# A change to a kernel

A Trainium2 kernel in raw Bass. Each change is traced through the code before it is run; then its result is given, and at the end why.

## The inputs

From the reference program:

~~~python
D_MODEL = 1024
BATCH = 1
SEQ = 256
DEPTH = 1
MIX_WIDTH = D_MODEL
S5_WIDTH = D_MODEL // 4
S5_GROUP_DIM = 16
S5_GROUPS = S5_WIDTH // S5_GROUP_DIM
S5_STATE = 64
SSD_INNER = MIX_WIDTH - S5_WIDTH
SSD_HEAD_DIM = 64
SSD_HEADS = SSD_INNER // SSD_HEAD_DIM
SSD_GROUPS = 4
SSD_HPG = SSD_HEADS // SSD_GROUPS
SSD_STATE = 128
SSD_CONV = 4
SSD_CHUNK = 128
SSD_CONV_DIM = SSD_INNER + 2 * SSD_GROUPS * SSD_STATE
IN_COLS = S5_WIDTH + SSD_INNER + SSD_CONV_DIM + SSD_HEADS
MEM_LEN = 256
XA_HEADS = 4
XA_HEAD_DIM = D_MODEL // XA_HEADS
D_FF = 256 * ((8 * D_MODEL // 3 + 255) // 256)
FFN_CONV = 3
NORM_EPS = 1e-6
DEPTH_2 = 2
N_MIXERS = 3
ROPE_THETA = 500000.0
BLOCK = 128
NEG_INF = -1e30
SWA_HEADS = 16
SWA_KV_HEADS = 4
SWA_HEAD_DIM = D_MODEL // SWA_HEADS
SWA_GROUP = SWA_HEADS // SWA_KV_HEADS
SWA_WINDOW = 128
SWA_ROT = SWA_HEAD_DIM // 4
RWKV_HEAD_DIM = 64
RWKV_HEADS = D_MODEL // RWKV_HEAD_DIM
RWKV_DECAY_LORA = 64
RWKV_A_LORA = 64
RWKV_GATE_LORA = 160
def setup_inputs(seed=0):
    out = dict(first_inputs(seed))
    for name, value in second_inputs(seed + 1).items():
        if name != "x":
            out[name + "_2"] = value
    return out
def setup_inputs(seed=0):
    import zlib
    import numpy as np
    out = dict(_drawn_inputs(seed))
    spreads = {}
    factors = {'s5_lambda_re': 200.0,
     's5_lambda_im': 3.067,
     's5_log_dt': 3.193,
     's5_b_re': 4.183,
     's5_b_im': 4.206,
     's5_c_re': 4.318,
     's5_c_im': 4.279,
     'ssd_conv_b': 3.603,
     'ssd_d': 4.634,
     'ssd_norm_w': 2.705,
     'xa_norm_w': 8.0,
     'mem_norm_w': 8.0,
     'ffn_norm_w': 3.228,
     'ffn_conv_b': 8.0,
     'swa_q_gain_2': 7.111,
     'swa_k_gain_2': 7.47,
     'swa_sinks_2': 8.0,
     'rwkv_w1_2': 4.171,
     'rwkv_w2_2': 4.148,
     'rwkv_lnx_b_2': 24.393,
     'ffn_conv_b_2': 3.328,
     'rwkv_lnx_w_2': 3.202}
    for name, (base, spread) in spreads.items():
        noise = np.random.default_rng([zlib.crc32(name.encode()), seed]).standard_normal(out[name].shape)
        drawn = base * np.exp(spread * noise) if base else spread * noise
        out[name] = __import__('jax').numpy.asarray(drawn.astype(out[name].dtype))
    for name, factor in factors.items():
        out[name] = (out[name] * factor).astype(out[name].dtype)
    return out
~~~

## The kernel

This version passes the check below. Parts that the changes do not touch are left out, as marked.

~~~python
import math
from contextlib import ExitStack
import concourse.bass as bass
import numpy as np
from concourse import mybir
D = 1024
T = 256
P = 128
TT = T // P
KB = D // P
S5_W, S5_TILES = 256, 8
INNER, HEADS, GROUPS = 768, 12, 4
# ... lines 13 to 15 left out
FB = 22
# ... lines 17 to 23 left out
RING = 3
CHUNKS = [("w_in", 6), ("xa_k", 2), ("xa_v", 2), ("w_out", 2), ("xa_q", 2), ("xa_o", 2),
          ("up0", 11), ("down0", 6), ("qkv", 3), ("swa_o", 2), ("up1", 11), ("down1", 6),
          ("rw_k_a", 1), ("lora1", 1), ("lora2", 1), ("rw_k_b", 1), ("rw_r", 2), ("rw_v", 2), ("rw_o", 2),
          ("up2", 11), ("down2", 6)]
FIRST_CHUNK, _n = {}, 0
for _name, _count in CHUNKS:
    FIRST_CHUNK[_name] = _n
    _n += _count
N_CHUNKS = _n
BANKS = 8
LEVELS = 6
STEPS = [(0, 0), (1, 0), (0, 1), (1, 1)]
# ... lines 37 to 54 stand in the diff
    return G["s5_bu_a"] + j if j < 4 else G["s5_bu_b"] + j - 4
def memory_group(name, i):
# ... lines 57 to 61 left out
def norm_group(norm, tt):
    return G[f"tx_{norm}_" + "ab"[1 - tt if norm == "ffn2" else tt]]
def key_products(j, src, half_pair):
    half = half_pair // 2
    return [(f"ab{j}{src}{half}{pp}", 1, "pair") for pp in range(2)]
def levels_of(j, lv):
    out = []
    for h in HALVES:
        out += [(f"yl{j}{lv}{h}", 1, "pair"), (f"tt{j}{lv}{h}", 1, "pair")] if lv else []
    return out + [(f"tl{j}{lv}{h}", 1, "pair") for h in HALVES]
def tail_groups(j, piece):
    return [(f"{piece}{j}{h}", 1, "pair" if piece[0] == "u" else 6 + h) for h in HALVES]
GATE_AT = {(3, 4): 1, (3, 5): 0}
TAIL_AT = {0: "xs", 1: "u1", 2: "x2", 3: "u2", 4: "ys", 5: "ss"}
def core_pieces(j, lv):
# ... lines 77 to 81 left out
    if (j, lv) in KEYS_AT:
        out += [("bk%d%d" % KEYS_AT[j, lv], 1, "pair")]
    if lv >= 4 and j + 1 < len(STEPS):
        out += key_products(j + 1, 0, 2 * (lv - 4))
    if (j, lv) in GATE_AT:
        out += [("gate%d" % GATE_AT[j, lv], 1, "pair")]
    if (j, lv) == (0, 2):
        out += [("tx_bonus", 1, 7)]
    if (j, lv) == (3, 5):
        out += [("ty1", 1, "pair")]
    return out
def _groups():
    out = [("tx_mix", 4), ("xbc", 7), ("tx_mem", 4), ("u", 1), ("dt", 1), ("s5_bu_a", 4, 0, 1, 2, 3), ("z", 4, 4, 5, 6, 7),
# ... lines 95 to 111 stand in the diff
    for j in range(len(STEPS)):
        for lv in range(LEVELS):
            out += levels_of(j, lv)
            out += core_pieces(j, lv)
        out += [(f"tf{j}{h}", 1, "pair") for h in HALVES]
# ... lines 117 to 123 stand in the diff
    first, bank_of, earlier, read_at = {}, [], [], []
# ... lines 125 to 135 stand in the diff
                banks = [kind[i]]
            reads[banks[0]] += 1
            earlier.append(sorted({users[b] for b in banks if b in users}))
            read_at.append((banks[0], reads[banks[0]]))
            for b in banks:
                users[b] = len(bank_of)
            bank_of.append(banks[0])
    return first, bank_of, earlier, read_at
G, BANK_OF, EARLIER, READ_AT = place_groups()
def chunk_last_group():
    last = {}
    def put(name, ends):
        for i, e in enumerate(ends):
            last[FIRST_CHUNK[name] + i] = e
    x = G["xbc"]
    put("w_in", [x + 1, x + 3, x + 5, G["dt"], G["z"] + 1, G["z"] + 3])
    for name in ("xa_k", "xa_v"):
        put(name, [memory_group(name, 1), memory_group(name, 3)])
    for name in ("xa_q", "rw_v"):
        put(name, [G[name] + 1, G[name] + 3])
    put("rw_r", [rw_group("rw_r", 1), rw_group("rw_r", 3)])
    for name in ("rw_k_a", "rw_k_b"):
        put(name, [G[name] + 1])
    for name, n in (("w_out", 2), ("xa_o", 2), ("swa_o", 2), ("rw_o", 2), ("qkv", 3)):
# ... lines 160 to 166 stand in the diff
CHUNK_LAST = chunk_last_group()
LENT = {FIRST_CHUNK["rw_o"]: G["ys21"], FIRST_CHUNK["rw_o"] + 1: G["ys21"], FIRST_CHUNK["up2"]: G["u231"]}
COLS = [("mix_norm", 8), ("lam_re", 8), ("lam_im", 8), ("log_dt", 8), ("s5_d", 2),
        ("conv_w", 4 * CONVB), ("conv_b", CONVB), ("ssd_norm", XB), ("xa_norm", 8), ("mem_norm", 8),
        ("ffn_norm0", 8), ("ffn_norm1", 8), ("ffn_norm2", 8), ("tok_norm0", 8), ("tok_norm1", 8),
        ("fcw0", 3 * FB), ("fcb0", FB), ("fcw1", 6 * FB), ("fcb1", 2 * FB),
        ("fcw2", 6 * FB), ("fcb2", 2 * FB),
# ... lines 174 to 185 left out
N_ROWS = _n
# ... lines 187 to 206 left out
    for fb in range(KB):
# ... lines 208 to 251 left out
def lay_out(i):
# ... lines 253 to 298 left out
    rows = np.concatenate([i["ssd_dt_bias"][0], i["ssd_a_log"][0], i["ssd_d"][0],
# ... lines 300 to 333 left out
def build(nc, io):
    ctx = ExitStack()
    with ctx:
        def sb(name, n, dt=F32):
            return ctx.enter_context(nc.sbuf_tensor(name, [P, n], dt))
        def sem(name):
            return ctx.enter_context(nc.semaphore(name))
# ... lines 341 to 353 left out
        rows = sb("rows", N_ROWS)
        small = sb("small", 900)
        ARENA = 30720
        arena = sb("arena", ARENA)
# ... lines 358 to 375 left out
        def row(name, n, k=0):
            return rows[:, ROW[name] + k:ROW[name] + k + n]
        ident = c_("ident", P)
        psum_full = sem("psum_full")
        bank_read = [sem(f"bank{i}_read") for i in range(BANKS)]
        chunk_in = [sem(f"chunk_in{i}") for i in range(RING)]
        def bank_sem(n):
            return bank_read[BANK_OF[n]]
        def when_read(n):
            return bank_read[READ_AT[n][0]], READ_AT[n][1]
        in_x = [sem(f"in_x{tt}") for tt in range(TT)]
        first_columns_in = sem("first_columns_in")
        down_chunk_used = sem("down_chunk_used")
# ... lines 389 to 400 left out
        s5_gelu_in = sem("s5_gelu_in")
        y_gated = sem("y_gated")
# ... lines 403 to 408 stand in the diff
        y_centred = sem("y_centred")
        y_normalised = sem("y_normalised")
# ... lines 411 to 476 left out
        def b_(n, width=512):
            return bank[BANK_OF[n]][:, 0:width]
# ... lines 479 to 517 left out
        qT = qT.rearrange("p (k t) -> p k t", k=KB)
        oT = oT.rearrange("p (k t) -> p k t", k=KB)
# ... lines 520 to 525 stand in the diff
        qkv = qkv.rearrange("p (t d) -> p t d", t=TT)
        w_sq = w_sq.rearrange("p (t d) -> p t d", t=TT)
# ... lines 528 to 530 left out
        slot = [arena[:, 2048 * i:2048 * i + 2048] for i in range(15)]
# ... lines 532 to 534 left out
        r_AR5 = [arena[:, 4096 + 4096 * d:8192 + 4096 * d].rearrange("p (k i a t) -> p k i a t", k=KB, i=TT, a=2)
# ... lines 536 to 544 left out
        whole = [slice(0, P - 1), slice(P - 1, T)]
# ... lines 546 to 587 left out
        r_mid = [mx[:, 16 * d:16 * d + 16] for d in range(2)]
        r_bon = tiny(32)
# ... lines 590 to 595 stand in the diff
        @block.sync
        def _(sync):
            for tt in range(TT):
                sync.wait_ge(in_x[tt], 16)
            first, first_src = [ap.rearrange("p (k c) -> p k c", k=KB) for ap in (ring[:, 0, :], io["wall"][0, :, :])]
            sync.dma_start(first[:, :, 0:256], first_src[:, :, 0:256]).then_inc(first_columns_in, 16)
            sync.dma_start(first[:, :, 256:512], first_src[:, :, 256:512]).then_inc(chunk_in[0], 16)
            for n in range(1, N_CHUNKS):
                if n == RING:
                    sync.dma_start(memraw, io["mem_tok"].rearrange("p (t d) -> p t d", t=TT)).then_inc(in_mem, 16)
                if n == FIRST_CHUNK["rw_o"]:
                    sync.wait_ge(psum_full, G["ab2011"] + 1)
                    sync.dma_start(gate_w, io["wall"][FIRST_CHUNK["lora2"], :, 2 * D:4 * D]).then_inc(in_gate, 16)
                    sync.wait_ge(psum_full, G["ab3011"] + 1)
                    for i in range(2):
                        sync.dma_start(lnx[:, i * D:(i + 1) * D], io["wide"][1 + i:2 + i, :].to_broadcast([P, D])).then_inc(in_lnx, 16)
                if n >= RING:
                    before = n - RING
                    if n in LENT:
                        sync.wait_ge(psum_full, LENT[n] + 1)
                    elif CHUNK_LAST[before] is not None:
# ... lines 617 to 624 stand in the diff
            steps = [0]
            def step(instruction):
                steps[0] += 1
                instruction.then_inc(act_step, 1)
            def settle():
                act.wait_ge(act_step, steps[0])
            A = nc.scalar.activation
            for tt in range(TT):
                act.dma_start(x[:, tt, :], io["x_tok"][:, tt * D:(tt + 1) * D]).then_inc(in_x[tt], 16)
            act.dma_start(cst[:, :], io["cst"]).then_inc(in_cst, 16)
            act.dma_start(prm[:, :], io["prm"]).then_inc(in_prm, 16)
            def square(k, tt, c, src, junk):
# ... lines 637 to 644 stand in the diff
                act.wait_ge(in_x[tt], 16)
                for c in range(2):
# ... lines 647 to 660 left out
            for i in range(7):
# ... lines 662 to 669 left out
                if i == 1:
                    for loaded, dst, src in ((in_rows, rows[:, :], io["rows"].to_broadcast([P, N_ROWS])),
# ... lines 672 to 682 left out
            A(uT, b_(G["u"]), ACT.Copy).then_inc(bank_sem(G["u"]), 1)
# ... lines 684 to 697 left out
            for i in range(2):
                act.wait_ge(psum_full, G["cb"] + i + 1)
                A(cb[:, i * 512:i * 512 + 512], b_(G["cb"] + i), ACT.Copy).then_inc(bank_sem(G["cb"] + i), 1)
            for q in range(3):
# ... lines 702 to 704 left out
                A(out, b_(n).rearrange("p (f t c) -> p f t c", f=2, t=TT), ACT.Copy).then_inc(bank_sem(n), 1)
            act.wait_ge(psum_full, G["b_tok"] + 1)
            A(btok, b_(G["b_tok"]), ACT.Copy).then_inc(bank_sem(G["b_tok"]), 1)
            def memory_values(i):
# ... lines 709 to 711 left out
                A(v_xa[:, tt, c * 512:c * 512 + 512], b_(n), ACT.Copy).then_inc(bank_sem(n), 1)
# ... lines 713 to 717 left out
            for i in range(4):
                n = memory_group("xa_k", i)
                act.wait_ge(psum_full, n + 1)
                A(kT[:, 2 * i:2 * i + 2, :], b3(n, 2, T), ACT.Copy).then_inc(bank_sem(n), 1)
# ... lines 722 to 725 left out
            for q in range(2):
                n = G["state"] + q
                act.wait_ge(psum_full, n + 1)
                A(prevT[:, 384 * q:384 * q + 384], b_(n, 384), ACT.Copy).then_inc(bank_sem(n), 1)
# ... lines 730 to 746 left out
            for i in range(4):
                n = G["xa_q"] + i
                act.wait_ge(psum_full, n + 1)
                A(qT[:, 2 * i:2 * i + 2, :], b3(n, 2, T), ACT.Copy).then_inc(bank_sem(n), 1)
# ... lines 751 to 758 left out
            for h in range(XA_H):
                n = G[f"xa_t{h}"]
                act.wait_ge(psum_full, n + 1)
                A(pT_xa[:, (h % 2) * 512:(h % 2) * 512 + 512], b_(n), ACT.Copy).then_inc(bank_sem(n), 1)
                n = G[f"xa_ov{h}"]
                act.wait_ge(psum_full, n + 1)
                A(oT[:, 2 * h:2 * h + 2, :], b3(n, 2, T), ACT.Copy).then_inc(bank_sem(n), 1)
            for tt in range(TT):
                squares_of_x(3, tt, "xa_o")
            act.wait_ge(psum_full, norm_group("ffn0", 1) + 1 + 1)
            act.dma_start(fnw, io["wide"][0:1, :].to_broadcast([P, D])).then_inc(in_fnw, 16)
            act.dma_start(swc, io["swc"]).then_inc(in_swc, 16)
            def ffn(i, value_conv):
                for c in range(11):
# ... lines 773 to 775 left out
                    nb_ = FB if i == 0 else 2 * FB
                    act.wait_ge(psum_full, n + 1)
                    if c >= 2:
                        act.wait_ge(act_ready, at - 1)
                    for j in range(2):
                        fb = 2 * c + j
                        ins = A(f_acc[:, (c % 2) * 512 + j * T:][:, :T], b_(n)[:, j * T:(j + 1) * T], ACT.Identity,
                                scale=col(f"fcw{i}", tap * nb_ + fb), bias=col(f"fcb{i}", fb))
                    ins.then_inc(gate_tap, 1)
                    if value_conv:
                        act.wait_ge(psum_full, n + 1 + 1)
                        for j in range(2):
                            fb = FB + 2 * c + j
                            ins = A(f_val[:, (c % 2) * 512 + j * T:][:, :T], b_(n + 1)[:, j * T:(j + 1) * T],
                                    ACT.Identity, scale=col(f"fcw{i}", tap * nb_ + fb), bias=col(f"fcb{i}", fb))
                        ins.then_inc(value_tap, 1)
# ... lines 792 to 797 stand in the diff
                for c in range(2):
                    square(5, tt, c, x, xn[:, tt, :])
            def qkv_out(tt, c):
                n = tile_group("qkv", tt, c)
                act.wait_ge(psum_full, n + 1)
                if c == 0:
                    A(qkv[:, tt, :].rearrange("p (m n) -> p m n", n=256)[:, 0:6:5, :], b3(n, 2, 256), ACT.Copy)
                    A(w_sq[:, tt, 0:256], b_(n, 256), ACT.Square).then_inc(bank_sem(n), 1)
                else:
                    at = slice(512 * c - 256, 512 * c + 256)
                    A(qkv[:, tt, at], b_(n), ACT.Copy)
# ... lines 809 to 826 left out
            def window_columns(u):
                n = G[f"sw_t{u}"]
                act.wait_ge(psum_full, n + 1)
                A(w_pT[:, (u % 4) * 1024:][:, :1024].rearrange("p (b n) -> p b n", b=2), pair_(n), ACT.Copy).then_inc(bank_sem(n), 1)
            def window_out(q):
                n = G[f"sw_ov{q}"]
                act.wait_ge(psum_full, n + 1)
                A(w_oT[:, 2 * q:2 * q + 2, :], b3(n, 2, T), ACT.Copy).then_inc(bank_sem(n), 1)
# ... lines 835 to 844 left out
            for tt in range(TT):
                squares_of_x(6, tt, "swa_o")
# ... lines 847 to 852 stand in the diff
                n = rw_group("rw_k", i)
                act.wait_ge(psum_full, n + 1)
                A(r_kT3[:, 2 * i:2 * i + 2, :], b3(n, 2, T), ACT.Copy)
# ... lines 856 to 879 left out
            def receptance_out(i):
                n = rw_group("rw_r", i)
                act.wait_ge(psum_full, n + 1)
                A(three(r_rT)[:, 2 * i:2 * i + 2, :], b3(n, 2, T), ACT.Copy).then_inc(bank_sem(n), 1)
            act.wait_ge(masks_made, 1)
            keys_out(0)
            for i in range(2):
                n = G["lora_w"] + i
                act.wait_ge(psum_full, n + 1)
                A(r_low[:, i * T:(i + 1) * T], b_(n, T), (ACT.Tanh, ACT.Copy)[i]).then_inc(bank_sem(n), 1)
# ... lines 890 to 912 left out
            for i in range(4):
# ... lines 914 to 916 left out
                A(r_vt[:, tt, c * 512:c * 512 + 512], b_(n), ACT.Copy).then_inc(bank_sem(n), 1)
            def evict_pair(dst, n):
                act.wait_ge(psum_full, n + 1)
                A(dst, quads_(n), ACT.Copy).then_inc(bank_sem(n), 1)
            def evict_turned(dst, n):
                act.wait_ge(psum_full, n + 1)
                A(dst, turned_(n), ACT.Copy).then_inc(bank_sem(n), 1)
# ... lines 924 to 927 left out
            def tail(j, piece):
                d = STEPS[j][0]
                for h in HALVES:
                    n = G[f"{piece}{j}{h}"]
                    act.wait_ge(psum_full, n + 1)
                    if piece[0] == "x":
                        A(Xb[h], b_(n), ACT.Copy).then_inc(bank_sem(n), 1)
                    else:
                        low = (piece == "u1") == (d == 0)
                        at = slice(0, HD) if low else slice(HD, P)
                        A(Ub[h][at].rearrange("p (b n) -> p b n", b=2), pair_(n)[at, :, 0:256], ACT.Copy).then_inc(bank_sem(n), 1)
            def y_tokens(tt):
                n = G[f"ty{tt}"]
                act.wait_ge(psum_full, n + 1)
                A(r_yt[:, tt, :].rearrange("p (b n) -> p b n", b=2), pair_(n), ACT.Copy).then_inc(bank_sem(n), 1)
            def y_columns(tt):
                for q in range(2):
                    n = G[f"tx_y{tt}"] + q
                    act.wait_ge(psum_full, n + 1)
                    A(r_oT[:, 4 * q:4 * q + 4, tt * P:(tt + 1) * P], b3(n, 4, P), ACT.Copy).then_inc(bank_sem(n), 1)
            for j in range(len(STEPS)):
                for lv in range(LEVELS):
# ... lines 950 to 952 left out
                    if (j, lv) in KEYS_AT:
# ... lines 954 to 958 left out
                        A(out, pair_(n).rearrange("p a (k c) -> p a k c", k=4), ACT.Copy).then_inc(bank_sem(n), 1)
                    if (j, lv) in GATE_AT:
# ... lines 961 to 963 left out
                        A(gate_t[:, tt * D:(tt + 1) * D].rearrange("p (b n) -> p b n", b=2), pair_(n), ACT.Copy).then_inc(bank_sem(n), 1)
# ... lines 965 to 968 left out
            for tt in (1, 0):
                act.wait_ge(y_centred, 2 - tt)
                A(gn_sq[:, tt * D:(tt + 1) * D], r_yt[:, tt, :], ACT.Square).then_inc(gn_square, 1)
# ... lines 972 to 975 left out
                if tt == 1:
                    y_tokens(0)
# ... lines 978 to 985 stand in the diff
            act.wait_ge(out_done, 16 * 2 * TT)
        @block.tensor
        def _(pe):
            mm = nc.tensor.matmul
            def free(n):
                for before in EARLIER[n]:
                    pe.wait_ge(*when_read(before))
            def chunk(name, i=0):
                n = FIRST_CHUNK[name] + i
                pe.wait_ge(chunk_in[n % RING], 16 * (n // RING + 1))
                return w(name, i)
# ... lines 997 to 1021 left out
            def features_after_norm(k, norm, name, xT):
                wc = chunk(name)
                order = (1, 0) if norm == "ffn2" else (0, 1)
                for tt in order:
                    if tt == order[1]:
                        norm_transposes(k, tt, norm_group(norm, tt), xn)
                    for q in range(2):
                        pe.wait_ge(*when_read(norm_group(norm, tt) + q))
# ... lines 1030 to 1190 left out
                    n = tile_group("w_out", tt, c)
# ... lines 1192 to 1203 left out
            for h in range(XA_H):
                n = G[f"xa_s{h}"]
                free(n)
                pe.wait_ge(*when_read(G["xa_q"] + h))
# ... lines 1208 to 1229 left out
            tokens_to_norm("xa_o", oT, 3, "ffn0")
            def ffn(i, k, after):
                features_after_norm(k, f"ffn{i}", f"up{i}", h_mid)
                for c in range(1, 11):
                    wc = chunk(f"up{i}", c)
# ... lines 1235 to 1263 stand in the diff
            def turn_heads(n, c0):
                free(n)
# ... lines 1266 to 1270 left out
            def last_heads(blocks):
                n, wc = tile_group("qkv", 1, 2), chunk("qkv", 2)
# ... lines 1273 to 1278 left out
            for q in range(2):
                pe.wait_ge(*when_read(norm_group("swa", 0) + q))
            for c in (0, 1):
                heads_of_tile(0, c)
            norm_transposes(5, 1, norm_group("swa", 1), xn)
            for q in range(2):
                pe.wait_ge(*when_read(norm_group("swa", 1) + q))
# ... lines 1286 to 1450 left out
            def tile_of(j):
                d, order = STEPS[j]
# ... lines 1453 to 1473 left out
            def turn(n, blocks_):
# ... lines 1475 to 1513 left out
            def x_start(j, h):
                d, order = STEPS[j]
# ... lines 1516 to 1531 left out
            def block_solve(j, h, piece):
                first = STEPS[j][0]
# ... lines 1534 to 1545 left out
            def x_finish(j, h):
                first = STEPS[j][0]
# ... lines 1548 to 1557 left out
            def y_out(j, h):
                d, order = STEPS[j]
# ... lines 1560 to 1678 left out
        def _(dve):
            steps = [0]
            def step(instruction):
                steps[0] += 1
                instruction.then_inc(dve_step, 1)
            def settle():
                dve.wait_ge(dve_step, steps[0])
# ... lines 1686 to 1689 left out
            def do(instruction):
                step(instruction)
                settle()
# ... lines 1693 to 1700 left out
            def residual(name, tt):
                for c in range(2):
                    n = tile_group(name, tt, c)
# ... lines 1704 to 1709 stand in the diff
                    normalise(k, tt, x, xn)
                    transposed(tt, norm_group(norm, tt), h_mid, gain)
# ... lines 1712 to 1728 left out
            halves = [col("conv_w", 0, 4 * CONVB), col("conv_b", 0, CONVB), col("fcw0", 0, 3 * FB), col("fcb0", 0, FB),
                      col("w0", 0, 16)]
            for i in (1, 2):
                halves += [col(f"fcw{i}", t * 2 * FB, FB) for t in range(3)] + [col(f"fcb{i}", 0, FB)]
# ... lines 1733 to 1805 left out
            stt(wi, wi, -1.0, t0, ALU.mult, ALU.subtract).then_inc(s5_cw, 1)
# ... lines 1807 to 1821 left out
            for j in range(S5_TILES):
# ... lines 1823 to 1845 left out
                if j == 6:
# ... lines 1847 to 1850 left out
                    tt_(dec, acs[:, 24:48], acs[:, 0:24], ALU.subtract).then_inc(acs_sub, 1)
# ... lines 1852 to 1952 left out
            def ffn(i):
                nb_ = FB if i == 0 else 2 * FB
                shifts = [(1, 1), (2, 0)] if i == 0 else [(1, 0), (-1, 2)]
                def taps(n, acc, first_fb):
                    for m, (s, tap) in enumerate(shifts):
# ... lines 1958 to 1964 left out
                        if m == 0:
                            settle()
                    ins.then_inc(bank_sem(n), 1)
                def finish(c):
                    at = 11 * i + c
                    acc, th, val = (f[:, (c % 2) * 512:][:, :512] for f in (f_acc, f_th, f_val))
# ... lines 1971 to 1973 left out
                    out = actT[:, 2 * c:2 * c + 2, :].rearrange("p k t -> p (k t)")
                    if i == 0:
# ... lines 1976 to 1978 left out
                        dve.wait_ge(*when_read(n + 1))
                        V.tensor_copy(mx[:, 0:1], mhalf).then_inc(act_ready, 1)
# ... lines 1981 to 1986 stand in the diff
                    taps(n, f_acc[:, (c % 2) * 512:][:, :512], 2 * c)
                    if i:
                        dve.wait_ge(value_tap, 11 * (i - 1) + c + 1)
# ... lines 1990 to 2000 stand in the diff
                normalise(5, tt, x, xn)
                transposed(tt, norm_group("swa", tt), h_mid, "tok_norm0")
# ... lines 2003 to 2005 left out
            def head_norms(tt, h0, count):
                for c in ((0, 1) if h0 == 0 else (2,)):
                    dve.wait_ge(*when_read(tile_group("qkv", tt, c)))
                part, root = qss[:, 20 * tt + h0:][:, :count], qrs[:, 20 * tt + h0:][:, :count]
                do(V.tensor_reduce(part, h64b(w_sq[:, tt, HD * h0:][:, :HD * count]), AX, ALU.add))
                do(ts_(part, part, 1 / HD, EPS, ALU.mult, ALU.add))
                do(newton_root(root, part, qrt[:, 0:count]))
                qk = h64b(qkv[:, tt, HD * h0:][:, :HD * count])
# ... lines 2014 to 2017 left out
                do(tt_(qk[:, keys:count, 0:rot], qk[:, keys:count, 0:rot], tiled(row("q_gain", rot), count - keys), ALU.mult))
                x1, x2 = qk[:, :, 0:HALF_ROT], qk[:, :, HALF_ROT:rot]
                cos_ = tiled(swc[:, SWC["cos"] + tt * HALF_ROT:][:, :HALF_ROT], count)
                sin_ = tiled(swc[:, SWC["sin"] + tt * HALF_ROT:][:, :HALF_ROT], count)
                t = [w_rope[:, m * 160:][:, :HALF_ROT * count].rearrange("p (h c) -> p h c", h=count) for m in range(4)]
                for m, (a, b) in enumerate(((x1, cos_), (x2, sin_), (x2, cos_), (x1, sin_))):
                    step(tt_(t[m], a, b, ALU.mult))
                settle()
                step(tt_(x1, t[0], t[1], ALU.subtract))
# ... lines 2027 to 2033 left out
            def window_max(u):
# ... lines 2035 to 2041 left out
                tt_(dsk[:, at], nb[:, at], sink_neg[:, at], ALU.subtract).then_inc(sw_max, 1)
# ... lines 2043 to 2069 left out
            settle()
# ... lines 2071 to 2073 left out
            def difference(part):
                at, half = whole[part // 2], slice(4 * (part % 2), 4 * (part % 2) + 4)
                before, after = slice(at.start, at.stop), slice(at.start + 2, at.stop + 2)
                do(tt_(x_diff[:, half, at], hT[:, half, before], hT[:, half, after], ALU.add))
                stt(x_diff[:, half, at], x_diff[:, half, at], 0.5, h_mid[:, half, at], ALU.mult, ALU.subtract).then_inc(diff_ready, 1)
                dve.wait_ge(diff_ready, part + 1)
            def mix(k, dst, blocks, at=slice(0, T)):
                for kb in blocks:
                    ins = stt(dst[:, kb, at], x_diff[:, kb, at], col("mu", 8 * k + kb), h_mid[:, kb, at], ALU.mult, ALU.add)
# ... lines 2083 to 2096 stand in the diff
            transposed(1, norm_group("rw", 1), h_mid, "tok_norm1")
            for q in range(2):
                dve.wait_ge(*when_read(norm_group("rw", 1) + q))
# ... lines 2100 to 2116 left out
            settle()
# ... lines 2118 to 2127 left out
            for d in range(2):
# ... lines 2129 to 2136 left out
                tt_(flat, flat, spread(r_mid[d], P), ALU.subtract).then_inc(cum_done, 1)
# ... lines 2138 to 2146 left out
            def decayed_keys(d):
# ... lines 2148 to 2152 left out
                before = 1 if d else -1
# ... lines 2154 to 2222 left out
            def y_sum(j, h):
                d, order = STEPS[j]
# ... lines 2225 to 2254 left out
            def group_norm(tt):
# ... lines 2256 to 2262 left out
                tt_(y16, y16, spread(mean, HD), ALU.subtract).then_inc(y_centred, 1)
# ... lines 2264 to 2273 left out
            dve.wait_ge(masks_made, 1)
# ... lines 2275 to 2308 left out
                y_sum(3, h)
            group_norm(0)
# ... lines 2311 to 2317 stand in the diff
            def step(instruction):
                steps[0] += 1
                instruction.then_inc(pool_step, 1)
            def settle():
                pool.wait_ge(pool_step, steps[0])
            g = nc.gpsimd
            def do(instruction):
                step(instruction)
                settle()
            def inverse_root(out, src, n, count, eps, name):
                do(g.tensor_scalar(src, src, 1 / count, eps, ALU.mult, ALU.add))
# ... lines 2329 to 2371 left out
            for j in range(S5_TILES):
# ... lines 2373 to 2380 left out
                m(Ei[:, j, :], sq1[:, T:2 * T], sq2[:, 0:T], ALU.subtract).then_inc(s5_h, 1)
# ... lines 2382 to 2389 left out
            g.tensor_copy(masks[:, :], masks_in).then_inc(masks_made, 1)
# ... lines 2391 to 2419 left out
def kernel(**inputs):
# ... lines 2421 to 2425 left out
    for name, a in arrays.items():
        io[name] = nc.dram_tensor(f"in_{name}", a.shape, mybir.dt.from_np(a.dtype), kind="ExternalInput").ap()
    io["y"] = nc.dram_tensor("out_y", (T, D), F32, kind="ExternalOutput").ap()
# ... lines 2429 to 2431 left out
~~~

## The check

Each version is built for the chip and then run in the instruction-level simulator with its race detector on. The run must end, and the outputs must be finite and agree with the reference within bounds. A version can fail by a data race, a semaphore race, a deadlock, NaN or inf, wrong values, a read of memory that it has not written, or a refusal by the build. The simulator fills memory that was never written with NaN and refuses most reads of bytes that still belong to an earlier tile.

## Change 1, to the kernel above

~~~diff
--- before.py
+++ after.py
@@ -37,18 +37,27 @@
 HALVES = (0, 1)
 SIDE = (slice(0, HD), slice(HD, P))
 KEYS_AT = {(0, 4): (0, 0), (0, 5): (0, 1), (2, 0): (1, 0), (2, 1): (1, 1)}
-def then_norm(name, first, norm):
-    return [(name + "_a", first), (f"tx_{norm}_a", 2), (name + "_b", 4 - first), (f"tx_{norm}_b", 2)]
+def then_norm(name, norm):
+    return [(name + "_a", 3), (f"tx_{norm}_a", 2), (name + "_b", 1), (f"tx_{norm}_b", 2)]
+DOWN_PRODUCTS = (1, 2, 6, 5, 3, 7, 4)
+def down_groups(name, norm=None):
+    out = [(name + "_first", 5, "turn", 0, 1, 2, 3, 4), (name + "_p7", 1, "turn", 5)]
+    out += [(f"tx_{norm}_a", 2, "turn", 7, 0)] if norm else []
+    return out + [(name + "_p4", 1, "turn", 6), (name + "_turned", 0, "turn")]
 QKV_ORDER = [(0, 0), (0, 1), (1, 0), (1, 1), (0, 2), (1, 2)]
 def tile_group(name, tt, c):
     if name == "qkv":
         n = QKV_ORDER.index((tt, c))
         return G["qkv_a"] + n if n < 2 else G["qkv_b"] + n - 2 if n < 5 else G["qkv_c"]
-    first = 2 if name[:4] == "down" else 3
+    if name[:4] == "down":
+        return G[name + "_first"] + (1, 4)[c] if tt == 0 else G[name + ("_p4", "_p7")[c]]
     if name == "rw_o":
         return (G["rw_o_c"], G["rw_o_b"])[c] if tt == 0 else G["rw_o_a"] + c
     at = 2 * tt + c
-    return G[name + "_a"] + at if at < first else G[name + "_b"] + at - first
+    return G[name + "_a"] + at if at < 3 else G[name + "_b"] + at - 3
+def product_group(name, product):
+    order = DOWN_PRODUCTS.index(product)
+    return G[name + "_first"] + order if order < 5 else G[f"{name}_p{product}"]
 def rw_group(name, i):
     return G[name + "_a"] + i if i < 2 else G[name + "_b"] + i - 2
 def s5_group(j):
@@ -95,17 +104,17 @@
            ("s5_bu_b", 4, 0, 1, 2, 3), ("cb", 2, 4, 5), ("x_tok", 3, 6, 7, 4), ("b_tok", 1, 5), ("xa_k_a", 2, 6, 7), ("acs", 1, 4),
            ("xa_k_b", 2, 5, 6), ("s5_y", 1), ("state", 2), ("row0", 4), ("xa_v_a", 1), ("s5_glu", 1), ("row1", 4), ("xa_v_b", 1),
            ("diag0", 2), ("diag1", 2), ("off", 2), ("xa_v_c", 2), ("tx_ssd", 3),
-           *then_norm("w_out", 3, "xa"), ("xa_q", 4)]
+           *then_norm("w_out", "xa"), ("xa_q", 4)]
     out += [(f"xa_s{h}", 1) for h in range(XA_H)]
     out += [x for h in range(XA_H) for x in ((f"xa_t{h}", 1), (f"xa_ov{h}", 1))]
-    out += then_norm("xa_o", 3, "ffn0") + [("up0", 22)] + then_norm("down0", 2, "swa")[:-1]
+    out += then_norm("xa_o", "ffn0") + [("up0", 22)] + down_groups("down0", "swa")
     out += [("qkv_a", 2, 0, 1), ("tx_swa_b", 2, 2, 3), ("qkv_b", 3, 4, 5, 7), ("k_tr", 1, 6), ("q_tr_a", 2, 2, 3)]
     out += [("sw_s0", 1, "pair0"), ("sw_s1", 1, "pair1"), ("qkv_c", 1, 6)]
     for u in range(8):
         out += [(f"sw_s{u + 2}", 1, f"pair{u % 2}")] * (u < 6) + [(f"sw_t{u}", 1, "pair2")] + [("q_tr_b", 2, 7, 6)] * (u == 1)
         out += [(f"sw_ov{u // 2 - 1}", 1, 6 + u // 2 % 2)] * (u > 0 and u % 2 == 0)
     out += [("sw_ov3", 1, 6)]
-    out += [("swa_o_a", 3, 0, 1, 7), ("tx_ffn1_a", 2, 2, 3), ("swa_o_b", 1, 4), ("tx_ffn1_b", 2, 5, 0), ("up1", 22), *then_norm("down1", 2, "rw"),
+    out += [("swa_o_a", 3, 0, 1, 7), ("tx_ffn1_a", 2, 2, 3), ("swa_o_b", 1, 4), ("tx_ffn1_b", 2, 5, 0), ("up1", 22), *down_groups("down1", "rw"), ("tx_rw_b", 2),
             ("rw_k_a", 2), ("lora_w", 1), ("lora_a", 1), ("wl", 8), ("lora_g", 1), ("rw_k_b", 2), ("al", 8), ("kk_ss", 1),
             ("rw_r_a", 2), ("kk_bc", 4), ("rw_r_b", 2), ("rw_v", 4), ("bonus", 1, 7)]
     out += key_products(0, 0, 0) + key_products(0, 0, 2)
@@ -117,7 +126,7 @@
     for piece in ("xs", "u1", "x2", "u2", "ys"):
         out += tail_groups(3, piece)
     out += [("tx_y1", 2), ("ty0", 1, "pair"), ("rw_o_a", 2), ("tx_y0", 2), ("rw_o_c", 1), ("tx_ffn2_a", 2), ("rw_o_b", 1), ("tx_ffn2_b", 2)]
-    out += [("up2", 22), ("down2_a", 2), ("down2_b", 2)]
+    out += [("up2", 22), *down_groups("down2")]
     return out
 FIXED_PAIRS = {f"pair{i}": [2 * i, 2 * i + 1] for i in range(3)}
 def place_groups():
@@ -125,11 +134,15 @@
     users, reads, single, pair = {}, [0] * BANKS, 0, 0
     for name, count, *kind in _groups():
         first[name] = len(bank_of)
+        if name[-7:] == "_turned":
+            single = (single + 6) % BANKS
         for i in range(count):
             if not kind:
                 banks, single = [single], (single + 1) % BANKS
             elif kind[0] == "pair":
                 banks, pair = [2 * pair, 2 * pair + 1], (pair + 1) % 3
+            elif kind[0] == "turn":
+                banks = [(single + kind[1 + i]) % BANKS]
             elif kind[0] in FIXED_PAIRS:
                 banks = FIXED_PAIRS[kind[0]]
             else:
@@ -160,7 +173,7 @@
         put(name, [tile_group(name, 0 if name == "rw_o" else 1, c) for c in range(n)])
     for i in range(3):
         put(f"up{i}", [G[f"up{i}"] + 2 * c + 1 for c in range(11)])
-        put(f"down{i}", [None] * 5 + [tile_group(f"down{i}", 1, 1)])
+        put(f"down{i}", [None] * 6)
     put("lora1", [G["lora_g"]])
     put("lora2", [G["al"] + 7])
     return last
@@ -403,6 +416,9 @@
         ssd_sumsq = sem("ssd_sumsq")
         xa_max = sem("xa_max")
         act_ready = sem("act_ready")
+        act_sums = sem("act_sums")
+        weight_sums = sem("weight_sums")
+        first_product = sem("first_product")
         sw_max = sem("sw_max")
         masks_made = sem("masks_made")
         cum_done = sem("cum_done")
@@ -520,6 +536,12 @@
         actT, f_acc, f_th, f_val = carve(8192, FB * T, 2 * 512, 2 * 512, 2 * 512)
         actT = actT.rearrange("p (k t) -> p k t", k=FB)
         fnw = carve(0, D)[0]
+        a_pairs = actT.rearrange("p (g o) t -> p g o t", o=2)
+        a_sum = [arena[:, at:at + 512 * n].rearrange("p (m g t) -> p m g t", m=4, t=P) for at, n in ((5120, 6), (25088, 5))]
+        T12, T34 = [[arena[:, at:at + 2048].rearrange("p (m g n) -> p m g n", m=2, g=2) for at in ats]
+                    for ats in ((3072, 16896, 20992), (1024, 18944, 23040))]
+        p1 = f_acc[:, 0:512]
+        p5 = f_th[:, 0:512]
         swc = carve(29000, N_SWC)[0]
         qkv, w_sq, w_qT, w_kT, w_rope, w_p, w_pT, w_oT = carve(
             0, 3072, 2560, 2048, 512, 640, 8 * 512, 8 * 512, 2048)
@@ -590,6 +612,10 @@
         ka_h, ka_1 = tiny(8), tiny(8)
         gn_s, gn_m, gn_q = tiny(32), tiny(32), tiny(32)
         sink_neg = gn_q
+        def act_sum(m, pair):
+            return a_sum[pair // 6][:, m - 1, pair % 6, :]
+        def weight_sum(m, pair):
+            return (T12, T34)[(m - 1) // 2][pair // 2 % 3][:, (m - 1) % 2, pair % 2, :]
         def w(name, i=0):
             return ring[:, (FIRST_CHUNK[name] + i) % RING, :]
         block = ctx.enter_context(nc.Block())
@@ -617,8 +643,8 @@
                         sync.wait_ge(psum_full, CHUNK_LAST[before] + 1)
                     else:
                         i, k = [(i, before - FIRST_CHUNK[f"down{i}"]) for i in range(3)
-                                if 0 <= before - FIRST_CHUNK[f"down{i}"] < 5][0]
-                        sync.wait_ge(down_chunk_used, 5 * i + k + 1)
+                                if 0 <= before - FIRST_CHUNK[f"down{i}"] < 6][0]
+                        sync.wait_ge(down_chunk_used, 6 * i + k + 1)
                 sync.dma_start(ring[:, n % RING, :], io["wall"][n, :, :]).then_inc(chunk_in[n % RING], 16)
         @block.scalar
         def _(act):
@@ -637,8 +663,12 @@
                 n = 4 * k + 2 * tt + c
                 at = slice(512 * c, 512 * c + 512)
                 A(junk[:, at], src[:, tt, at], ACT.Square, scale=1 / 32, accum_out=ss[:, n:n + 1]).then_inc(sumsq, 1)
+            def copy_first_product(i):
+                n = product_group(f"down{i}", 1)
+                act.wait_ge(psum_full, n + 1)
+                A(p1, b_(n), ACT.Copy).then_inc(first_product, 1)
             def squares_of_x(k, tt, name):
-                for c in range(2):
+                for c in ((1, 0) if name[:4] == "down" and tt else (0, 1)):
                     act.wait_ge(*when_read(tile_group(name, tt, c)))
                     square(k, tt, c, x, xn[:, tt, :])
             for tt in range(TT):
@@ -792,6 +822,7 @@
                     act.wait_ge(*when_read(n))
                     A(f_th[:, (c % 2) * 512:][:, :512], f_acc[:, (c % 2) * 512:][:, :512], ACT.Tanh).then_inc(gate_tanh, 1)
             ffn(0, False)
+            copy_first_product(0)
             for tt in range(TT):
                 squares_of_x(4, tt, "down0")
                 act.wait_ge(x_final_norm, tt + 1)
@@ -847,6 +878,7 @@
             act.dma_start(back, io["back"]).then_inc(in_back, 16)
             act.dma_start(masks_in, io["masks"]).then_inc(in_masks, 16)
             ffn(1, True)
+            copy_first_product(1)
             for tt in range(TT):
                 squares_of_x(7, tt, "down1")
             def keys_out(i):
@@ -978,8 +1010,9 @@
             for tt in (1, 0):
                 squares_of_x(8, tt, "rw_o")
             ffn(2, True)
-            for tt in range(TT):
-                for c in range(2):
+            copy_first_product(2)
+            for tt in range(TT):
+                for c in ((1, 0) if tt else (0, 1)):
                     act.wait_ge(*when_read(tile_group("down2", tt, c)))
                     at = slice(512 * c, 512 * c + 512)
                     act.dma_start(io["y"][tt * P:(tt + 1) * P, at], x[:, tt, at]).then_inc(out_done, 16)
@@ -1235,29 +1268,42 @@
                     for j in range(2):
                         features(G[f"up{i}"] + 2 * c + j, wc, (256 * j, 256 * j + P), h_mid)
                 name = f"down{i}"
-                def down(fb, tt):
-                    wc = chunk(name, fb // 4)
-                    for c in range(2):
-                        ins = mm(b_(tile_group(name, tt, c)), lhsT=actT[:, fb, tt * P:(tt + 1) * P],
-                                 rhs=wc[:, (fb % 4) * D + c * 512:][:, :512], start=fb == 0, stop=fb == FB - 1)
-                        if fb == FB - 1:
-                            ins.then_inc(psum_full, 1)
-                    if fb % 4 == 3 and tt == 1:
+                def product(m, pair):
+                    even, odd = [[actT[:, 2 * pair + k, tt * P:(tt + 1) * P] for tt in range(TT)] for k in range(2)]
+                    wc = w(name, pair // 2)
+                    rows = [[wc[:, (2 * (pair % 2) + k) * D + 512 * c:][:, :512] for c in range(2)] for k in range(2)]
+                    a, b = {1: (even[0], rows[0][0]), 2: (odd[0], rows[1][0]), 3: (act_sum(4, pair), rows[1][1]),
+                            4: (odd[1], weight_sum(4, pair)), 5: (act_sum(1, pair), weight_sum(1, pair)),
+                            6: (act_sum(2, pair), weight_sum(2, pair)), 7: (act_sum(3, pair), weight_sum(3, pair))}[m]
+                    n = product_group(name, m)
+                    if pair == 0:
+                        free(n)
+                    ins = mm(b_(n), lhsT=a, rhs=b, start=pair == 0, stop=pair == FB // 2 - 1)
+                    if pair == FB // 2 - 1:
+                        ins.then_inc(psum_full, 1)
+                    return ins
+                for pair in range(FB // 2):
+                    if pair % 2 == 0:
+                        chunk(name, pair // 2)
+                    pe.wait_ge(act_ready, 11 * i + pair + 1)
+                    product(1, pair)
+                    product(2, pair)
+                    pe.wait_ge(act_sums, 6 * i + pair // 2 + 1)
+                    pe.wait_ge(weight_sums, 6 * i + pair // 2 + 1)
+                    product(6, pair)
+                    product(5, pair)
+                    ins = product(3, pair)
+                    if pair < 6:
+                        product(7, pair)
+                        ins = product(4, pair)
+                    if pair % 2:
                         ins.then_inc(down_chunk_used, 1)
-                for tt in range(TT):
-                    for c in range(2):
-                        free(tile_group(name, tt, c))
-                for fb in range(16):
-                    pe.wait_ge(act_ready, 11 * i + fb // 2 + 1)
-                    for tt in range(TT):
-                        down(fb, tt)
-                for fb in range(16, FB):
-                    pe.wait_ge(act_ready, 11 * i + fb // 2 + 1)
-                    down(fb, 0)
-                for fb in range(16, FB):
-                    if fb == 20 and after:
+                for pair in range(6, FB // 2):
+                    product(7, pair)
+                for pair in range(6, FB // 2):
+                    if pair == 9 and after:
                         norm_transposes(after[0], 0, norm_group(after[1], 0), xn)
-                    down(fb, 1)
+                    product(4, pair)
             ffn(0, 3, (5, "swa"))
             def heads_of_tile(tt, c):
                 tokens(tile_group("qkv", tt, c), chunk("qkv", c), 0, 512, h_mid, tt)
@@ -1704,6 +1750,39 @@
                     dve.wait_ge(psum_full, n + 1)
                     part = x[:, tt, c * 512:(c + 1) * 512]
                     tt_(part, part, b_(n), ALU.add).then_inc(bank_sem(n), 1)
+            def down_first(i):
+                name, x11, x12 = f"down{i}", x[:, 0, 0:512], x[:, 0, 512:D]
+                x21, x22 = x[:, 1, 0:512], x[:, 1, 512:D]
+                n = {m: product_group(name, m) for m in DOWN_PRODUCTS}
+                dve.wait_ge(first_product, i + 1)
+                step(tt_(x11, x11, p1, ALU.add))
+                dve.wait_ge(psum_full, n[2] + 1)
+                settle()
+                tt_(x11, x11, b_(n[2]), ALU.add).then_inc(bank_sem(n[2]), 1)
+                dve.wait_ge(psum_full, n[6] + 1)
+                tt_(p1, p1, b_(n[6]), ALU.add).then_inc(bank_sem(n[6]), 1)
+                dve.wait_ge(psum_full, n[5] + 1)
+                dve.wait_ge(*when_read(n[6]))
+                tt_(p5, p1, b_(n[5]), ALU.add).then_inc(bank_sem(n[5]), 1)
+                dve.wait_ge(*when_read(n[5]))
+                tt_(x12, x12, p5, ALU.add).then_inc(bank_sem(n[1]), 1)
+                dve.wait_ge(psum_full, n[3] + 1)
+                dve.wait_ge(*when_read(n[1]))
+                tt_(x12, x12, b_(n[3]), ALU.add).then_inc(bank_sem(n[3]), 1)
+                step(tt_(x21, x21, p1, ALU.add))
+                step(tt_(x22, x22, p5, ALU.add))
+            def down_second(i):
+                name, x21, x22 = f"down{i}", x[:, 1, 0:512], x[:, 1, 512:D]
+                n7, n4 = product_group(name, 7), product_group(name, 4)
+                dve.wait_ge(psum_full, n7 + 1)
+                settle()
+                step(tt_(x21, x21, b_(n7), ALU.add))
+                tt_(x22, x22, b_(n7), ALU.add).then_inc(bank_sem(n7), 1)
+                dve.wait_ge(psum_full, n4 + 1)
+                settle()
+                tt_(x21, x21, b_(n4), ALU.add).then_inc(bank_sem(n4), 1)
+            def down_part(i, tt):
+                (down_first, down_second)[tt](i)
             def residual_and_norm(name, k, norm, gain):
                 for tt in ((1, 0) if norm == "ffn2" else (0, 1)):
                     residual(name, tt)
@@ -1981,6 +2060,30 @@
                     else:
                         dve.wait_ge(*when_read(n + 1))
                         tt_(out, th, val, ALU.mult).then_inc(act_ready, 1)
+                def sums_of_act(g):
+                    pairs = slice(2 * g, min(2 * g + 2, FB // 2))
+                    dve.wait_ge(act_ready, 11 * i + pairs.stop)
+                    a11, a12, a21, a22 = [a_pairs[:, pairs, k, tt * P:(tt + 1) * P] for tt in range(TT) for k in range(2)]
+                    at = slice(pairs.start % 6, pairs.start % 6 + pairs.stop - pairs.start)
+                    s1, s2, s3, s4 = [a_sum[g // 3][:, m, at, :] for m in range(4)]
+                    step(tt_(s1, a21, a22, ALU.add))
+                    step(tt_(s3, a11, a21, ALU.subtract))
+                    settle()
+                    do(tt_(s2, s1, a11, ALU.subtract))
+                    tt_(s4, a12, s2, ALU.subtract).then_inc(act_sums, 1)
+                def sums_of_weights(g):
+                    n, count = FIRST_CHUNK[f"down{i}"] + g, 2 if g < 5 else 1
+                    dve.wait_ge(chunk_in[n % RING], 16 * (n // RING + 1))
+                    if g >= 3:
+                        dve.wait_ge(down_chunk_used, 6 * i + g - 3 + 1)
+                    rows = w(f"down{i}", g).rearrange("p (g o n) -> p g o n", g=2, o=2)[:, 0:count, :, :]
+                    b11, b12, b21, b22 = [rows[:, :, k, 512 * c:512 * c + 512] for k in range(2) for c in range(2)]
+                    t1, t2, t3, t4 = [t[g % 3][:, m, 0:count, :] for t in (T12, T34) for m in range(2)]
+                    step(tt_(t1, b12, b11, ALU.subtract))
+                    step(tt_(t3, b22, b12, ALU.subtract))
+                    settle()
+                    do(tt_(t2, b22, t1, ALU.subtract))
+                    tt_(t4, b21, t2, ALU.subtract).then_inc(weight_sums, 1)
                 for c in range(11):
                     n = G[f"up{i}"] + 2 * c
                     dve.wait_ge(gate_tap, 11 * i + c + 1)
@@ -1990,11 +2093,19 @@
                         taps(n + 1, f_val[:, (c % 2) * 512:][:, :512], FB + 2 * c)
                     if c:
                         finish(c - 1)
+                    if c and c % 2 == 0:
+                        sums_of_act(c // 2 - 1)
+                if i == 1:
+                    dve.wait_ge(masks_made, 1)
+                sums_of_weights(0)
                 finish(10)
+                sums_of_act(5)
+                for g in range(1, 6):
+                    sums_of_weights(g)
             ffn(0)
             dve.wait_ge(in_fnw, 16)
             for tt in range(TT):
-                residual("down0", tt)
+                down_part(0, tt)
                 dve.wait_ge(rstd_ready, RSTD_AT[4, tt])
                 stt(x[:, tt, :], x[:, tt, :], rstd[:, 8 + tt:9 + tt], fnw, ALU.mult, ALU.mult).then_inc(x_final_norm, 1)
                 dve.wait_ge(x_final_norm, tt + 1)
@@ -2083,14 +2194,14 @@
                 ins.then_inc(x_mixed, 1)
             def mixed_keys(part):
                 mix(2, x_k, range(4 * (part % 2), 4 * (part % 2) + 4), whole[part // 2])
-            residual("down1", 0)
+            down_first(1)
             normalise(7, 0, x, xn)
             transposed(0, norm_group("rw", 0), h_mid, "tok_norm1")
             for q in range(2):
                 dve.wait_ge(*when_read(norm_group("rw", 0) + q))
             difference(0)
             mixed_keys(0)
-            residual("down1", 1)
+            down_second(1)
             difference(1)
             normalise(7, 1, x, xn)
             mixed_keys(1)
@@ -2311,7 +2422,7 @@
             residual_and_norm("rw_o", 8, "ffn2", "ffn_norm2")
             ffn(2)
             for tt in range(TT):
-                residual("down2", tt)
+                down_part(2, tt)
         @block.gpsimd
         def _(pool):
             steps = [0]
~~~

### Trace

1. The hunks in order.
   - Helpers: `then_norm` loses its count argument. `DOWN_PRODUCTS`, `down_groups` and `product_group` are new, and `tile_group` maps down tiles onto products.
   - `_groups` and `place_groups`: down groups take "turn" banks relative to `single`, and a zero-count `_turned` entry advances `single` by 6.
   - `chunk_last_group`: `down{i}` becomes `[None] * 6`.
   - Semaphores `act_sums`, `weight_sums` and `first_product` are new.
   - Arena views: `a_pairs`, `a_sum`, `T12`, `T34`, `p1`, `p5`.
   - Sync: the down wait goes from 5 per FFN to 6 per FFN.
   - ACT: `copy_first_product` is added, and tile 1 takes its columns in the order (1, 0).
   - PE: seven products per pair replace the direct products.
   - DVE: `down_first`, `down_second`, `sums_of_act` and `sums_of_weights`, with calls replacing `residual`.

2. Is the algebra right? `s1=a21+a22`, `s2=s1-a11`, `s3=a11-a21`, `s4=a12-s2`; `t1=b12-b11`, `t2=b22-t1`, `t3=b22-b12`, `t4=b21-t2`. Products: P1=a11·b11, P2=a12·b21, P3=s4·b22, P4=a22·t4, P5=s1·t1, P6=s2·t2, P7=s3·t3.
   - DVE forms x11+=P1+P2 and x12+=P1+P6+P5+P3. It also forms x21+=P1+P6+P7+P4 and x22+=P1+P6+P5+P7.
   - These are the Winograd sums, with the sign of `t4` turned so that P4 is added. The values are right.

3. Do the views fit? `a_sum` covers 5120..8192 and 25088..27648. The T buffers cover 1024..5120 and 16896..25088. `actT` with the f buffers covers 8192..16896, `fnw` 0..1024, and `swc` starts at 29000. None of these overlap.
   - Pair 10 lands at `a_sum[1]` index 4 of 5, and `at` for g=5 is 4..5, which agrees.
   - Where `x_diff`, `x_k`, `masks_in` and `back` lie is left out, so overlap with them cannot be settled.

4. Banks and group order. Relative banks: products 1, 2, 6, 5, 3 on 0..4, P7 on 5, the transposes on 7 and 0, P4 on 6. Does PE complete groups in the numbering that `psum_full` assumes?
   - At pair 10 the calls 1, 2, 6, 5, 3 stop in that order. P7 stops next, the transposes run at pair 9 of the last loop, and P4 stops last. This matches `down_groups`.
   - The transpose on bank 0 follows product 1. That bank's increment is on `tt_(x12, x12, p5, ALU.add).then_inc(bank_sem(n[1]), 1)`, which comes after `first_product` was waited for.

5. DVE hazards in `down_first`. Adding P6 into `p1` follows a `settle()` that covers the x11 read of `p1`. `p5` waits on `when_read(n[6])`, x12 waits on `when_read(n[5])`, and P3's add waits on `when_read(n[1])`.
   - `down_second` settles before adding onto x21 and x22, and again before P4.
   - ACT's squares wait on products 2 and 3 for tile 0, then on 7 and 4 for tile 1. Those increments sit on the final writes of x11, x12, x22 and x21.
   - `p1` overwrites `f_acc` only after product 1 completes. That product waited for `act_ready` at 11i+11, so `finish(10)` is over.

6. The sums. `sums_of_act(0)` runs at c=2 and needs `act_ready` 11i+2; `finish(0)` and `finish(1)` precede it. At c=10 g=4 needs 11i+10, and `finish(9)` precedes it. g=5 follows `finish(10)`. That gives six `act_sums` increments per FFN, matching PE's `6 * i + pair // 2 + 1`.
   - `weight_sums` also gets six. For g=3 the wait is `down_chunk_used` 6i+1, before T buffer 0 is overwritten.
   - The increment after pair 1 sits on product 4, the last reader of pairs 0 and 1. For i=0 the waits are 1, 2, 3, which pairs 1, 3 and 5 supply.

7. Does `down_chunk_used` reach what its waiters ask? The only increment printed is PE's:
   `if pair % 2:` / `ins.then_inc(down_chunk_used, 1)`.
   - `for pair in range(FB // 2)` with FB=22 gives pairs 0..10.
   - Odd pairs are 1, 3, 5, 7, 9: five increments, releasing chunks 0..4.
   - Pair 10 is the sole pair of chunk 5 and is even, so it increments nothing.
   - The two trailing loops over pairs 6..10 call `product` without this increment. `product` itself increments only `psum_full`.
   - After FFN 0 the value is 5.

8. Who asks for 6? Sync, for chunk n, takes `before = n - RING` with RING=3. Let d be `FIRST_CHUNK["down0"]`. Chunks d..d+5 are down0, and d+6..d+8 are qkv 0, 1, 2.
   - n=d+6: before is down0 chunk 3, wait 4, met.
   - n=d+7: before is chunk 4, wait 5, met after pair 9.
   - n=d+8: before is chunk 5. It is not in `LENT`, and `CHUNK_LAST[before]` is now None by `put(f"down{i}", [None] * 6)`. The comprehension with `< 6` gives i=0, k=5, so the wait is `6 * 0 + 5 + 1` = 6.
   - The old code covered chunk 5 by its last group on `psum_full`; that route has been removed.

9. Can a later increment supply the sixth? The next is pair 1 of FFN 1 on PE. Before it, PE runs `last_heads`, with `chunk("qkv", 2)`, which waits on `chunk_in` for n=d+8. That DMA is queued on sync behind the unmet wait.
   - PE waits for sync's chunk while sync waits for PE's later increment: a cycle. No DVE or ACT line printed increments `down_chunk_used`.
   - The factor 6i in the FFN 1 and FFN 2 waits would fall short in the same way.

10. Weighing. The algebra, sum buffers, banks and DVE ordering close on the printed lines. Unseen arena neighbours (`x_diff`, `x_k` against T34 while the last P4 pairs run) are only a possibility, and matter only in FFN 1, which is never reached. The missing sixth release holds on every schedule and stops the run between down0 and the last qkv chunk. The forecast is a hang: sync on `down_chunk_used` ≥ 6 at value 5, PE on qkv chunk 2.

Verdict before the run: it deadlocks (chance of passing: 3 in 100).

### Result

The version deadlocked.

~~~text
DeadlockException: Deadlock detected!
simulate(): machine quiescent with 41 timeline(s) still parked — deadlock:
  core 0 I-124: parked on SemWait { wait: SyncWait { sync_type: semaphore, id: 115, ant_name: Some("down_chunk_used"), wait_mode: sem_ge_imm, wait_value: Some(6), wait_reg: None }, receive_overhead_ns: 0 }
  core 0 I-2715: parked on SemWait { wait: SyncWait { sync_type: semaphore, id: 111, ant_name: Some("chunk_in2"), wait_mode: sem_ge_imm, wait_value: Some(192), wait_reg: None }, receive_overhead_ns: 12 }
  core 0 I-522: parked on SemWait { wait: SyncWait { sync_type: semaphore, id: 100, ant_name: Some("psum_full"), wait_mode: sem_ge_imm, wait_value: Some(135), wait_reg: None }, receive_overhead_ns: 8 }
  core 0 I-8162: parked on SemWait { wait: SyncWait { sync_type: semaphore, id: 100, ant_name: Some("psum_full"), wait_mode: sem_ge_imm, wait_value: Some(136), wait_reg: None }, receive_overhead_ns: 7 }
[cut]
~~~

## Trying a fix

Steps 7 to 9 found this. I-124 is sync's wait for `down_chunk_used` ≥ 6. I-2715 needs `chunk_in2` ≥ 192, the load of qkv chunk 2 queued behind it. A sixth release per FFN is missing; it must follow pair 10's direct ring reads. The message is cut.

~~~diff
--- before.py
+++ after.py
@@ -1300,5 +1300,7 @@
                         ins.then_inc(down_chunk_used, 1)
                 for pair in range(6, FB // 2):
-                    product(7, pair)
+                    ins = product(7, pair)
+                    if pair == 6:
+                        ins.then_inc(down_chunk_used, 1)
                 for pair in range(6, FB // 2):
                     if pair == 9 and after:
~~~

Product 7 of pair 6 follows every ring read of chunk 5 on PE, after the `weight_sums` wait that covers DVE's reads. It carries no other increment, whereas pair 10's products already signal `psum_full`. Counts become 6, 12 and 18, as the waits ask. FFN 1 and FFN 2 now run for the first time; arena neighbours on left-out lines remain the main risk, but passing is more likely. Chance of passing: 77 in 100.

The patched version passed the check.

The run confirms the cure: the patched version passed, though it was not run on a chip. Nothing the change set out to do is lost, and the load of qkv chunk 2 waits for one product beyond PE's last ring read of chunk 5: product 7 of pair 6, after product 3 of pair 10. The forecast's "as the waits ask" is false for 18: in FFN 2 no printed wait exceeds 6 * 2 + 2 + 1 = 15. The check asked for no other change.

## Why change 1 failed

The deciding rule is arithmetic in the code: a counter has to be raised at least as often as each wait asks, by work that does not itself depend on that wait. Before the change, `[None] * 5 + [tile_group(f"down{i}", 1, 1)]` released chunk 5 through `psum_full`. The Trainium skill's page on debugging hangs names unsatisfiable semaphore waits as a cause of hangs, so a chip would hang too.

The trace in hindsight. The forecast was right. Steps 7 and 8 decided it, by counting five increments against six chunks and naming the waiter.

Step 9 has a false sentence: "The factor 6i in the FFN 1 and FFN 2 waits would fall short in the same way." In FFN 2 the highest waits on sync and DVE are both 6 * 2 + 2 + 1 = 15, and without the sixth increment the count still reaches 15. In FFN 1 DVE's highest is 9 against 10; only sync's 11 and 12, for chunks 4 and 5, exceed it (not run).

Step 9's PE order rests partly on left-out lines; the parked waits fit it. Step 3's doubt about `x_diff` concerns code that the failing version never reached; the patched version passed the check.

To carry over. When a ring slot's release moves from a last-group wait to a per-chunk counter, count the increments over the whole loop, including a short last chunk whose final pair may miss the increment's condition, against every wait value, leaving out the increments that themselves depend on that wait.
